# A change to a kernel

A Trainium2 kernel in raw Bass. Each change is traced through the code before it is run; then its result is given, and at the end why.

## The inputs

From the reference program:

~~~python
D_MODEL = 1024
BATCH = 1
SEQ = 128
DEPTH = 1
DEC_BATCH = 1
DEC_SEQ = 512
PAST_LEN = 128
GRID_W = 64
Q_BLOCK = 128
RMS_EPS = 1e-6
ROPE_THETA = 10000.0
N_MOD = 6
H_A = 8
KV_A = 2
HD_A = 128
H_B = 8
Q_LORA = 256
KV_LORA = 128
NOPE_B = 128
ROPE_B = 64
VD_B = 128
N_EXPERTS = 64
TOP_K = 8
N_GROUPS = 8
TOPK_GROUPS = 4
D_EXPERT = 256
D_SHARED = 256
ROUTED_SCALE = 2.5
EXPERT_BLOCK = 128
IN_SIZES = (H_A * HD_A, KV_A * HD_A, KV_A * HD_A, Q_LORA, KV_LORA, ROPE_B, D_MODEL, D_MODEL)
D_IN = H_A * HD_A + 2 * KV_A * HD_A + Q_LORA + KV_LORA + ROPE_B + 2 * D_MODEL
kernel_name = 'hybrid_gqa_mla_moe_diffusion_step'
~~~

The reference program's inputs, by name, type and shape:

~~~text
x_prompt: float32 [1, 128, 1024]
x_sample: float32 [1, 512, 1024]
c: float32 [1, 1024]
cache_gqa_k: float32 [1, 1, 2, 128, 128]
cache_gqa_v: float32 [1, 1, 2, 128, 128]
cache_mla_ckv: float32 [1, 1, 128, 128]
cache_mla_krope: float32 [1, 1, 128, 64]
c_ctx: float32 [1024]
w_mod: float32 [1, 1024, 6144]
b_mod: float32 [1, 6144]
norm1_g: float32 [1, 1024]
norm2_g: float32 [1, 1024]
w_in: float32 [1, 1024, 4032]
gqa_qn: float32 [1, 128]
gqa_kn: float32 [1, 128]
mla_qa_g: float32 [1, 256]
mla_kva_g: float32 [1, 128]
w_qb: float32 [1, 256, 1536]
w_kvb: float32 [1, 128, 2048]
mla_qn_nope: float32 [1, 128]
mla_qn_rope: float32 [1, 64]
mla_kn_nope: float32 [1, 128]
mla_kn_rope: float32 [1, 64]
w_oa: float32 [1, 1024, 1024]
w_ob: float32 [1, 1024, 1024]
w_out: float32 [1, 1024, 1024]
w_router: float32 [1, 1024, 64]
router_bias: float32 [1, 64]
w_e1: float32 [1, 64, 1024, 256]
w_e3: float32 [1, 64, 1024, 256]
w_e2: float32 [1, 64, 256, 1024]
w_s1: float32 [1, 1024, 256]
w_s3: float32 [1, 1024, 256]
w_s2: float32 [1, 256, 1024]
~~~

## The kernel

This version passes the check below. Parts that the changes do not touch are left out, as marked.

~~~python
from contextlib import ExitStack
import numpy as np
import concourse.bass as bass
from concourse import mybir
F32 = mybir.dt.float32
F32R = mybir.dt.float32r
I32 = mybir.dt.int32
ALU = mybir.AluOpType
ACT = mybir.ActivationFunctionType
AX_X = mybir.AxisListType.X
P = 128
D = 1024
SEQ, LAT, PAST = 128, 512, 128
TOK = SEQ + LAT
NT = TOK // P
KT = D // P
GRID_W = 64
EPS = 1e-6
THETA = 10000.0
N_MOD = 6
HA, KVA, HD = 8, 2, 128
HB, QL, KVL, NOPE, ROPE, VD = 8, 256, 128, 128, 64, 128
KEYS = TOK + PAST
NK = KEYS // P
NE, TOPK, NG, TOPG = 64, 8, 8, 4
FE = 256
ROUTED_SCALE = 2.5
BIG = 1e30
OVF = TOK * TOPK // P
NBLK = NE + OVF
RING = 4
C_QA, C_KA, C_VA = 0, 1024, 1280
C_CQ, C_CKV, C_KR = 1536, 1792, 1920
C_GA, C_GB = 1984, 3008
ZN = C_GA - C_KA
Z_K, Z_V, Z_CQ, Z_CKV, Z_KR = 0, 256, 512, 768, 896
# ... lines 37 to 41 left out
    def at(self, off, *shape, rows=P):
        n = int(np.prod(shape))
        t, base = (self.tensors[0], 0) if off < self.border else (self.tensors[1], self.border)
        v = t[0:rows, off - base:off - base + n]
        if len(shape) == 2:
            v = v.rearrange("p (a b) -> p a b", a=shape[0])
        if len(shape) == 3:
            v = v.rearrange("p (a b c) -> p a b c", a=shape[0], b=shape[1])
        return v
# ... lines 51 to 54 left out
def build(nc, I, O, S, ctx):
    def sb(name, shape, dt=F32):
        return ctx.enter_context(nc.sbuf_tensor(name, shape, dt))
    def sem(name):
        return ctx.enter_context(nc.semaphore(name))
    M_H, M_OA, M_OB, M_R, M_SC, M_TB = 0, 5120, 10240, 15360, 31744, 40320
    M_END = M_TB + 9728
    mem_at = -(-nc.sbuf_base // 32) * 32
    mem = Mem(sb("mem_h", [P, M_OA]), sb("mem", [P, M_END - M_OA]), M_OA)
# ... lines 64 to 71 left out
    psum = ctx.enter_context(nc.psum_tensor("psum", [P, 4096], F32))
    def bank(b, n=1):
        return psum[:, b * 512:(b + n) * 512]
# ... lines 75 to 91 left out
    SCALE_A = float(HD) ** -0.5
    SCALE_B = float(NOPE + ROPE) ** -0.5
# ... lines 94 to 126 left out
        def __init__(self, eng, s, n=0):
# ... lines 128 to 169 left out
        def _(pool):
            pool.memset(nhalf[:, :], -0.5).then_inc(s_p, 1)
            pool.memset(invlen[:, 0:2], 1.0 / HD).then_inc(s_p, 1)
            pool.memset(invlen[:, 2:3], 1.0 / QL).then_inc(s_p, 1)
            pool.memset(invlen[:, 3:4], 1.0 / KVL).then_inc(s_p, 1)
            pool.memset(invlen[:, 4:5], 1.0 / ROPE).then_inc(s_p, 1)
            pool.wait_ge(s_sqx, NT)
            pool.wait_ge(s_p, 5)
            pool.tensor_scalar(ss, ss, 1.0 / D, EPS, ALU.mult, ALU.add).then_inc(s_p, 1)
            pool.wait_ge(s_p, 6)
            pool.tensor_tensor(rstd, ss, nhalf[:, 0:NT], ALU.pow).then_inc(s_rstd, 1)
# ... lines 181 to 264 left out
    wkvb_at = -(-nc.sbuf_base // 32) * 32
# ... lines 266 to 299 left out
        def _(sp):
            for g in range(KVA):
                sp.dma_start(cache[:, g * HD:(g + 1) * HD], I["cache_gqa_k"][0, 0, g]).then_inc(s_cache, 16)
                sp.dma_start(vA[:, 1, g, :], I["cache_gqa_v"][0, 0, g]).then_inc(s_vc, 16)
            sp.dma_start(cache[:, 256:384], I["cache_mla_ckv"][0, 0]).then_inc(s_cache, 16)
            sp.dma_start(cache[:, 384:448], I["cache_mla_krope"][0, 0]).then_inc(s_cache, 16)
            sp.dma_start(kgB, I["mla_kva_g"].to_broadcast([P, KVL])).then_inc(s_cache, 16)
            sp.dma_start(wq, w_in_v[:, :, C_QA:C_KA]).then_inc(s_wq, 16)
            sp.dma_start(wkvb, I["w_kvb"][0]).then_inc(s_wkvb, 16)
            sp.wait_ge(s_zn, 1)
            for g in range(KVA):
                sp.dma_start(O["gk"][0, 0, g], zn[0][:, Z_K + g * HD:Z_K + (g + 1) * HD]).then_inc(s_out, 16)
                sp.dma_start(O["gv"][0, 0, g], vA[:, 0, g, :]).then_inc(s_out, 16)
            sp.dma_start(O["ckv"][0, 0], zn[0][:, Z_CKV:Z_CKV + KVL]).then_inc(s_out, 16)
            sp.dma_start(O["kr"][0, 0], zn[0][:, Z_KR:Z_KR + ROPE]).then_inc(s_out, 16)
            sp.wait_ge(s_out, 16 * 6)
# ... lines 316 to 379 left out
        def _(pool):
            for t in range(NT):
                pool.wait_ge(s_zm, t + 1)
                pool.tensor_scalar(ss, ss, EPS, None, ALU.add).then_inc(s_p2, 1)
                pool.wait_ge(s_p2, t + 1)
                pool.tensor_tensor(rstd, ss, nhalf[:, 0:5], ALU.pow).then_inc(s_zr, 1)
# ... lines 386 to 465 left out
    MODS = 4
# ... lines 467 to 470 left out
    PROJECT = ((0, 1), (2, 3), (4,), (), ())
    s_mrow = sem("s_mrow")
    KEY_TILES = [2, 3, 4, 5, 1]
# ... lines 474 to 478 left out
    def attend(kind, oT, kT_of, v_of):
# ... lines 480 to 482 left out
        s = {n: nc.alloc_semaphore(name=f"s_{kind}_{n}") for n in names}
        nh = HA
        NS = 2 if mla else 1
# ... lines 486 to 488 left out
                def _(sp):
                    for q, w, c in ((0, w_in_v, C_GA), (1, w_oa_v, 0)):
                        sp.dma_start(wraw[0][:, q], w[:, :, c:c + P]).then_inc(s_mwf, 16)
            else:
                @block.sync
                def _(sp):
                    sp.dma_start(modrow, I["b_mod"][:, 2 * D:6 * D].to_broadcast([2, MODS * D])).then_inc(s["br"], 16)
                    sp.dma_start(gainrow, I["norm2_g"].to_broadcast([2, D])).then_inc(s["br"], 16)
                    sp.dma_start(wmh, w_mod_v[:, :, 2 * D:2 * D + 512]).then_inc(s["wm"], 16)
                    with sp.Fori(1, nh) as h:
                        sp.wait_ge(s["M"], h)
                        sp.dma_start(wmh, w_mod_v[:, :, bass.ds(h * 512 + 2 * D, 512)]).then_inc(s["wm"], 16)
                    sp.wait_ge(s["mr"], 1)
                    sp.dma_start(S["mod_rows"].rearrange("(v y) d -> y v d", y=2),
                                 modrow.rearrange("y (v d) -> y v d", v=MODS)).then_inc(s_mrow, 16)
                    sp.wait_ge(s_mrow, 16)
# ... lines 505 to 545 left out
                def values(h, t):
                    pe.wait_ge(s["TeV"], NT * h + t + 1)
                    if t == 0:
                        pe.wait_ge(s["vh"], h + 1)
                        if not mla:
                            pe.wait_ge(s["Me"], h + 1)
                        pe.matmul(pC, vh[:, 0, :], pTc, start=True, stop=True).then_inc(s["C"], 1)
                        return
                    pe.wait_ge(s["TeA"], (NT - 1) * h + t)
                    if t == 1:
                        pe.wait_ge(s["Oe"], h + 1)
                    for j, kt in enumerate(KEY_TILES):
                        mm = pe.matmul(pO[:, (t - 1) * P:t * P], vh[:, kt, :], pT[:, j, (t - 1) * P:t * P],
                                       start=(j == 0), stop=(j == 4))
                    if t == NT - 1:
                        mm.then_inc(s["O"], 1)
# ... lines 562 to 646 left out
            def _(pool):
                ns = NT * NS
                def prep(h):
                    pool.wait_ge(s["ms"], h + 1)
                    pool.tensor_tensor(hrs[:, 0:ns], hss[:, 0:ns], nhalf[:, 0:ns], ALU.pow).then_inc(s["rs"], 1)
                def copy_v(h):
                    pool.tensor_copy(vh, v_of(h)).then_inc(s["vh"], 1)
                prep(0)
                copy_v(0)
                with pool.Fori(0, nh - 1) as h:
                    prep(h + 1)
                    pool.wait_ge(s["O"], h + 1)
                    copy_v(h + 1)
# ... lines 660 to 771 left out
    kss = [small[:, 100 + 6 * b:106 + 6 * b] for b in range(2)]
    krs = [small[:, 112 + 6 * b:118 + 6 * b] for b in range(2)]
    names = ("kv", "sq", "ss", "ms", "rs", "kn", "v", "T", "e")
    sk = {n: sem(f"s_k_{n}") for n in names}
    KV = NOPE + VD
    pKV = [psum[:, 1536 * b:1536 * (b + 1)].rearrange("p (k c) -> p k c", c=KV) for b in range(2)]
    pKT = psum[:, 3072:3072 + KEYS]
    with nc.Block() as block:
        @block.sync
        def _(sp):
            sp.dma_start(wqb, I["w_qb"][0].rearrange("(k p) n -> p k n", p=P)).then_inc(s_wqb, 16)
        @block.tensor
        def _(pe):
            pe.wait_ge(s_wkvb, 16)
            def expand(h, b, first=False):
                if not first:
                    pe.wait_ge(sk["v"], h)
                for kt in range(NK):
                    mm = pe.matmul(pKV[b][:, kt, :], ckvT[:, kt * P:(kt + 1) * P], wkvb[:, bass.ds(h * KV, KV)],
# ... lines 791 to 811 left out
        def _(act):
            def squares(h, b):
                act.wait_ge(sk["kv"], h + 1)
                act.activation(kz[b].rearrange("p (k d) -> p k d", k=NK), pKV[b][:, :, 0:NOPE], ACT.Square)\
                   .then_inc(sk["sq"], 1)
            def take_v(h, b):
                act.wait_ge(sk["kn"], h + 1)
                act.activation(vB[:, :, bass.ds(h, 1), :].rearrange("p k a d -> p k (a d)"), pKV[b][:, :, NOPE:KV],
                               ACT.Copy).then_inc(sk["v"], 1)
            act.sem_inc(sk["v"], 1)
            squares(0, 0)
            with act.Fori(0, HB // 2 - 1) as i:
                for b in range(2):
                    squares(2 * i + b + 1, 1 - b)
                    take_v(2 * i + b, b)
            squares(HB - 1, 1)
            take_v(HB - 2, 0)
            take_v(HB - 1, 1)
        @block.gpsimd
        def _(pool):
            with pool.Fori(0, HB // 2) as i:
                for b in range(2):
                    pool.wait_ge(sk["ms"], 2 * i + b + 1)
                    pool.tensor_tensor(krs[b], kss[b], nhalf[:, 0:NK], ALU.pow).then_inc(sk["rs"], 1)
# ... lines 836 to 866 left out
    HALF = TOK // 2
    def parts(name, byte):
        return nc.alloc_sbuf_tensor_at(name, [P, KT, TOK], F32R, offset=byte)
    def wparts(name, byte):
        return nc.alloc_sbuf_tensor_at(name, [P, 2, KT, P], F32R, offset=byte)
    hHi, hLo = parts("h_hi", mem_at + 4 * M_R), parts("h_lo", mem_at + 4 * M_H)
# ... lines 873 to 880 left out
    s_mw = [sem(f"s_mw{b}") for b in range(2)]
    s_wout = sem("s_wout")
    names = ("wh", "wl", "xh", "xl", "g", "mm", "sig", "x", "m")
    sg = {n: sem(f"s_g_{n}") for n in names}
    with nc.Block() as block:
        def over_chunks(eng, do):
            for phase in range(2):
                do(phase, 8 * phase, 0, 0)
                do(phase, 8 * phase + 1, 1, 1)
                with eng.Fori(1, KT // 2) as i:
                    for b in range(2):
                        do(phase, 2 * i + 8 * phase + b, 2 * i + b, b)
        @block.sync
        def _(sp):
            def load(phase, c, j, b):
                if isinstance(c, int) and c == 0:
                    return
                if not (isinstance(c, int) and c == 1):
                    sp.wait_ge(sg["mm"], c - 1)
                for q, (w, o) in enumerate((((w_in_v, C_GA), (w_oa_v, 0)), ((w_in_v, C_GB), (w_ob_v, 0)))[phase]):
                    sp.dma_start(wraw[b][:, q], w[:, :, bass.ds(j * P + o, P)]).then_inc(s_mw[b], 16)
                if isinstance(c, int) and c == 1:
                    sp.dma_start(wout, I["w_out"][0].rearrange("(k p) n -> p k n", p=P)).then_inc(s_wout, 16)
            over_chunks(sp, load)
        @block.tensor
        def _(pe):
            def chunk(phase, c, j, b):
                if not (isinstance(c, int) and c < 2):
                    pe.wait_ge(sg["m"], 2 * c - 2)
                for q, (hi, lo) in enumerate((((hHi, hLo), (oAHi, oALo)), ((hHi, hLo), (oBHi, oBLo)))[phase]):
                    pe.wait_ge(sg["wl"], 2 * c + q + 1)
                    for f in range(2):
                        cols_ = slice(f * HALF, (f + 1) * HALF)
                        out = bank(4 * b + 2 * q + f)[:, 0:HALF]
                        for k in range(KT):
                            if isinstance(c, int) and j == 0 and f == 0 and (phase == 0 or q == 1):
                                pe.wait_ge(sg["xl"], 8 * (q + phase) + k + 1)
                            pe.matmul(out, whi[b][:, q, k, :], hi[:, k, cols_], start=(k == 0), stop=False)
                            pe.matmul(out, whi[b][:, q, k, :], lo[:, k, cols_], start=False, stop=False)
                            mm = pe.matmul(out, wlo[b][:, q, k, :], hi[:, k, cols_], start=False,
                                           stop=(k == KT - 1))
                    mm.then_inc(sg["g" if q == 0 else "mm"], 1)
            over_chunks(pe, chunk)
# ... lines 924 to 962 left out
        def _(pool):
            def weights_lo(phase, c, j, b):
                for q in range(2):
                    pool.wait_ge(sg["wh"], 2 * c + q + 1)
                    pool.tensor_tensor(wlo[b][:, q, :, :], wraw[b][:, q], whi[b][:, q, :, :].bitcast(F32),
                                       ALU.subtract).then_inc(sg["wl"], 1)
            over_chunks(pool, weights_lo)
        @block.vector
        def _(dve):
            def rows_lo(n, hi, lo, raw):
                for k in range(KT):
                    dve.wait_ge(sg["xh"], 8 * n + k + 1)
                    dve.tensor_tensor(lo[:, k, :], raw[:, k, :], hi[:, k, :].bitcast(F32), ALU.subtract).then_inc(sg["xl"], 1)
            def combine(phase, c, j, b):
                if isinstance(c, int) and c == 0:
                    rows_lo(0, hHi, hLo, hT)
                    rows_lo(1, oAHi, oALo, oA)
                if isinstance(c, int) and c == 8:
                    rows_lo(2, oBHi, oBLo, oB)
                dve.wait_ge(sg["sig"], c + 1)
                dve.wait_ge(sg["mm"], c + 1)
                for f in range(2):
                    m = mT[:, bass.ds(j, 1), f * HALF:(f + 1) * HALF].rearrange("p a t -> p (a t)")
                    y = bank(4 * b + 2 + f)[:, 0:HALF]
                    if phase == 0:
                        dve.tensor_tensor(m, sig[f], y, ALU.mult).then_inc(sg["m"], 1)
                    else:
                        dve.tensor_tensor(part[f], sig[f], y, ALU.mult).then_inc(sg["x"], 1)
                if phase == 1:
                    dve.wait_ge(sg["x"], 2 * c - 14)
                    for f in range(2):
                        m = mT[:, bass.ds(j, 1), f * HALF:(f + 1) * HALF].rearrange("p a t -> p (a t)")
                        dve.tensor_tensor(m, m, part[f], ALU.add).then_inc(sg["m"], 1)
            over_chunks(dve, combine)
    modb = mem.at(M_OA, 8, D)
    h2T = hT
    x1 = mem.at(M_TB, NT, D)
    xres = [mem.at(M_TB + 5120 + 1024 * b, D) for b in range(2)]
    h2 = mem.at(M_TB + 7168, D)
# ... lines 1002 to 1018 left out
    tabs = mem.at(M_TB + 9288, NBLK + RING, 4).bitcast(I32)
    w13 = [mem.at(M_R + 6144 * ((u + 1) % RING), 2, KT, FE) for u in range(RING)]
    w2 = [mem.at(M_R + 6144 * ((u + 1) % RING) + 4096, 2, D) for u in range(RING)]
    SH = RING - 1
# ... lines 1023 to 1141 left out
        def _(act):
            for t in range(NT):
                act.wait_ge(sr["x"], 2 * t + 2)
                if t >= 1:
                    act.wait_ge(sr["hp"], t)
                    act.wait_ge(s_hp, 16 * t)
                act.activation(h2p, x1[:, t, :], ACT.Square, accum_out=RS1).then_inc(sr["sq"], 1)
                act.wait_ge(sr["h"], 2 * t + 2)
                act.activation(h2p.rearrange("q (k p) -> q k p", k=KT), h2.rearrange("q (p k) -> q k p", k=KT),
                               ACT.Copy).then_inc(sr["hp"], 1)
                act.wait_ge(sr["T"], t + 1)
                act.activation(h2T[:, 4:8, t * P:(t + 1) * P], bank(5).rearrange("p (k t) -> p k t", k=4), ACT.Copy)\
                   .then_inc(sr["teA"], 1)
                act.wait_ge(sr["lg"], t + 1)
                act.activation(sc[:, t, :], bank(6)[:, t * NE:(t + 1) * NE], ACT.Sigmoid).then_inc(sr["sc"], 1)
        @block.gpsimd
        def _(pool):
            for t in range(NT):
                pool.wait_ge(sr["sq"], t + 1)
                pool.tensor_scalar(RS1, RS1, 1.0 / D, EPS, ALU.mult, ALU.add).then_inc(sr["ms"], 1)
                pool.wait_ge(sr["ms"], t + 1)
                pool.tensor_tensor(RS2, RS1, nhalf[:, 0:1], ALU.pow).then_inc(sr["rs"], 1)
# ... lines 1164 to 1192 left out
    B0 = M_TB + 5120
    hs = mem.at(B0, FE)
    gg = mem.at(B0 + 256, FE)
    gT = mem.at(B0 + 512, 2, P)
# ... lines 1197 to 1212 left out
    s_acc = sem("s_acc")
# ... lines 1214 to 1223 left out
    s_w13 = [sem(f"s_w13_{u}") for u in range(RING)]
    s_w2 = [sem(f"s_w2_{u}") for u in range(RING)]
    w13_src = [I[n][0].rearrange("e (p k) n -> p e k n", k=KT) for n in ("w_e1", "w_e3")]
    w2_src = I["w_e2"][0].rearrange("e (f p) n -> p e f n", p=P)
    def load_w13(sp, n, u):
        for a in range(2):
            sp.dma_start(w13[u][:, a], w13_src[a][:, bass.ds(n, 1)].rearrange("p e k n -> p (e k) n"))\
              .then_inc(s_w13[u], 16)
    def load_w2(sp, n, u):
        sp.dma_start(w2[u], w2_src[:, bass.ds(n, 1)].rearrange("p e f n -> p (e f) n")).then_inc(s_w2[u], 16)
    xg = [mem.at(B0 + 768 + 1024 * b, D) for b in range(2)]
    xT = mem.at(B0 + 2816, KT, P)
    yb = [mem.at(M_OB + 2560 + 1024 * b, D) for b in range(2)]
    held = sb("held", [1, 2])
    gi = [sb(f"gi{b}", [P, 1], I32) for b in range(2)]
    si = sb("si", [P, 1], I32)
    names = ("gi", "si", "Tx", "xeV", "xeA", "u", "sl", "g", "Th", "te", "y", "yV", "yA", "z")
    se = {n: sem(f"s_e_{n}") for n in names}
    s_xg = [sem(f"s_xg{b}") for b in range(2)]
    s_sc = sem("s_sc")
    pX, pH, pG, pY = psum[:, 0:1024], bank(2), bank(3), psum[:, 2048:3072]
    def wslot(tab, n, w):
        return tab[:, bass.ds(n, 1), w:w + 1].rearrange("p n w -> p (n w)")
    with nc.Block() as block:
        @block.sync
        def _(sp):
            for u in range(SH):
                load_w13(sp, u, u)
                load_w2(sp, u, u)
            for t in range(NT - 1):
                sp.wait_ge(sh["ye"], t + 1)
                sp.dma_start(S["sums"][t * P:(t + 1) * P, :], ysh[:, t, :]).then_inc(s_acc, 16)
            sp.wait_ge(s_tsc, 16 * NT * TOPK)
            sp.dma_start(tabs[:, 0:NBLK, :], S["slots"].rearrange("(p n) w -> p n w", n=NBLK)).then_inc(s_tab, 16)
            sp.wait_ge(sh["ye"], NT)
            sp.dma_start(S["sums"][(NT - 1) * P:NT * P, :], ysh[:, NT - 1, :]).then_inc(s_acc, 16)
        @block.tensor
        def _(pe):
# ... lines 1262 to 1305 left out
        def _(act):
            def silu(t):
                act.wait_ge(sh["h"], t + 1)
                act.activation(hs, up_bank(t)[:, 0:FE], ACT.Silu).then_inc(sh["si"], 1)
            silu(0)
            for t in range(NT):
                act.wait_ge(sh["T"], t + 1)
                act.activation(gT.rearrange("p f t -> p (f t)"), bank(1)[:, 0:256], ACT.Copy).then_inc(sh["te"], 1)
                if t + 1 < NT:
                    act.wait_ge(sh["g"], t + 1)
                    silu(t + 1)
                act.wait_ge(sh["y"], t + 1)
                act.activation(ysh[:, t, :], bank(2, 2), ACT.Copy).then_inc(sh["ye"], 1)
        @block.gpsimd
        def _(pool):
            pool.wait_ge(s_tin, 16)
            for n in range(NT * TOPK):
                if n % TOPK == 0:
                    pool.wait_ge(s_k8, 2 * (n // TOPK + 1))
                pool.indirect_dma_start(out=S["slots"], out_offset=bass.IndirectOffsetOnAxis(ap=kidx[:, n:n + 1], axis=0),
                                        in_=recs[:, n, :], in_offset=None,
                                        bounds_check=P * NBLK - 1, oob_is_err=False).then_inc(s_tsc, 16)
            pool.wait_ge(s_tab, 16)
            pool.wait_ge(s_hp, 16 * NT)
            pool.wait_ge(se["z"], 2)
            for n in range(2):
                pool.tensor_copy(gi[n][:, :], wslot(tabs, n, 0)).then_inc(se["gi"], 1)
                pool.wait_ge(se["gi"], n + 1)
                pool.indirect_dma_start(out=xg[n], out_offset=None, in_=S["h2"],
                                        in_offset=bass.IndirectOffsetOnAxis(ap=gi[n][:, 0:1], axis=0),
                                        bounds_check=TOK - 1, oob_is_err=False).then_inc(s_xg[n], 16)
        @block.vector
        def _(dve):
            def product(t):
                dve.wait_ge(sh["si"], t + 1)
                if t >= 1:
                    dve.wait_ge(sh["T"], t)
                dve.tensor_tensor(gg, hs, up_bank(t)[:, FE:2 * FE], ALU.mult).then_inc(sh["g"], 1)
            chain = Chain(dve, s_rv)
            dve.wait_ge(s_hp, 16 * NT)
            select(dve, NT - 1)
            product(0)
            dve.wait_ge(s_cnt, 1)
# ... lines 1349 to 1388 left out
                    dve.tensor_scalar(ecol, ecol, float(NE - 1), None, ALU.min).then_inc(s_ec, 1)
                    chain(dve.tensor_scalar(nblk[:, :], oend[0:1, NE - 1:NE], float(NE), None, ALU.add))
            dve.wait_ge(s_k8, 2 * NT)
            for b in range(2):
                dve.memset(xg[b], 0.0).then_inc(se["z"], 1)
            dve.wait_ge(s_er, 1)
            chain(dve.tensor_copy(ove[:, :], bank(7)[0:1, 0:P]))
            for t in range(2, NT):
                product(t)
    with nc.Block() as block:
        def run(eng, step, total=None):
            for u in range(RING):
                step(u, 0, u, lambda k, u=u: None if u >= k else False)
            with eng.Fori(1, NE // RING) as i:
                for u in range(RING):
                    step(RING * i + u, i, u, lambda k: None)
            nb = eng.value_load(nblk[0:1, 0:1], min_val=NE, max_val=NBLK)
            with eng.Fori(NE // RING, NBLK // RING + 1) as i:
                with eng.If(RING * i - 3 < nb):
                    for u in range(RING):
                        n = RING * i + u
                        step(n, i, u, lambda k, n=n: n - k < nb)
            return nb
        def due(eng, cond, what):
            if cond is None:
                what()
            elif cond is not False:
                with eng.If(cond):
                    what()
        @block.sync
        def _(sp):
            def step(n, u):
                if not (isinstance(n, int) and n < SH):
                    if not (isinstance(n, int) and n < RING):
                        sp.wait_ge(se["u"], n - RING + 1)
                    load_w13(sp, n, u)
                if not (isinstance(n, int) and n <= SH):
                    if not (isinstance(n, int) and n <= RING):
                        sp.wait_ge(se["y"], n - RING)
                    load_w2(sp, n - 1, (u - 1) % RING)
# ... lines 1429 to 1450 left out
        @block.gpsimd
        def _(pool):
            pool.wait_ge(s_acc, 16 * NT)
            def hold(pool, c=0):
                pool.tensor_tensor(held[:, c:c + 1], nhalf[0:1, 0:1], nhalf[0:1, 0:1], ALU.add)
            def step(n, i, u, guard):
                first = isinstance(n, int)
                def gather():
                    if first and u < 2:
                        return
                    pool.wait_ge(se["Tx"], n - 1)
                    pool.tensor_copy(gi[u % 2][:, :], wslot(tabs, n, 0)).then_inc(se["gi"], 1)
                    pool.wait_ge(se["gi"], n + 1)
                    hold(pool)
                    pool.indirect_dma_start(out=xg[u % 2], out_offset=None, in_=S["h2"],
                                            in_offset=bass.IndirectOffsetOnAxis(ap=gi[u % 2][:, 0:1], axis=0),
                                            bounds_check=TOK - 1, oob_is_err=False).then_inc(s_xg[u % 2], 16)
                def scatter():
                    m = n - 3
                    if not (first and u == 3):
                        pool.wait_ge(s_sc, 16 * m)
                        hold(pool, 1)
                    pool.tensor_copy(si[:, :], wslot(tabs, m, 0)).then_inc(se["si"], 1)
                    pool.wait_ge(se["si"], m + 1)
                    pool.wait_ge(se["yV"], m + 1)
                    pool.wait_ge(se["yA"], m + 1)
                    hold(pool)
                    pool.indirect_dma_start(out=S["sums"], out_offset=bass.IndirectOffsetOnAxis(ap=si[:, 0:1], axis=0),
                                            in_=yb[(u - 3) % 2], in_offset=None, compute_op=ALU.add,
                                            bounds_check=TOK - 1, oob_is_err=False).then_inc(s_sc, 16)
                due(pool, guard(0), gather)
                due(pool, guard(3), scatter)
            nb = run(pool, step)
            pool.wait_ge(s_sc, nb * 16)
        @block.tensor
        def _(pe):
            def step(n, i, u, guard):
                def turn_x():
                    pe.wait_ge(s_xg[u % 2], 32 * i + 16 * (u // 2 + 1))
                    for k in range(KT):
                        tr = pe.transpose(pX[:, k * P:(k + 1) * P], xg[u % 2][:, k * P:(k + 1) * P], ident[:, :])
                    tr.then_inc(se["Tx"], 1)
                def down():
                    v = (u - 2) % RING
                    pe.wait_ge(se["te"], n - 1)
                    pe.wait_ge(s_w2[v], 16 * (i + 1 if u >= 2 else i))
                    if not (isinstance(n, int) and u == 2):
                        pe.wait_ge(se["yV"], n - 2)
                        pe.wait_ge(se["yA"], n - 2)
                    for c in range(2):
                        for f in range(2):
                            mm = pe.matmul(pY[:, c * 512:(c + 1) * 512], gT[:, f, :],
                                           w2[v][:, f, c * 512:(c + 1) * 512], start=(f == 0), stop=(f == 1))
                    mm.then_inc(se["y"], 1)
                def turn_g():
                    pe.wait_ge(se["g"], n)
                    for f in range(2):
                        tr = pe.transpose(pG[:, f * P:(f + 1) * P], gg[:, f * P:(f + 1) * P], ident[:, :])
                    tr.then_inc(se["Th"], 1)
                def up():
                    pe.wait_ge(se["xeV"], n + 1)
                    pe.wait_ge(se["xeA"], n + 1)
                    pe.wait_ge(s_w13[u], 32 * (i + 1))
                    for k in range(KT):
                        mm = pe.matmul(pH.rearrange("p (a n) -> p a n", a=2), xT[:, k, :], w13[u][:, :, k, :],
                                       start=(k == 0), stop=(k == KT - 1))
                    mm.then_inc(se["u"], 1)
                due(pe, guard(0), turn_x)
                due(pe, guard(2), down)
                due(pe, guard(1), turn_g)
                due(pe, guard(0), up)
            run(pe, step)
        @block.scalar
        def _(act):
            def step(n, i, u, guard):
                def take_x():
                    act.wait_ge(se["Tx"], n + 1)
                    act.activation(xT[:, 4:8, :].rearrange("p k t -> p (k t)"), pX[:, 512:1024], ACT.Copy)\
                       .then_inc(se["xeA"], 1)
                def take_y():
                    m = n - 2
                    act.wait_ge(se["y"], m + 1)
                    if not (isinstance(n, int) and m < 2):
                        act.wait_ge(s_sc, 16 * (m - 1))
                    act.activation(yb[u % 2][:, 512:1024], pY[:, 512:1024], ACT.Copy,
                                   scale=wslot(tabs, m, 2).bitcast(F32)).then_inc(se["yA"], 1)
                def silu():
                    act.wait_ge(se["u"], n + 1)
                    if not (isinstance(n, int) and u == 0):
                        act.wait_ge(se["g"], n)
                    act.activation(hs, pH[:, 0:FE], ACT.Silu).then_inc(se["sl"], 1)
                due(act, guard(0), take_x)
                due(act, guard(2), take_y)
                due(act, guard(0), silu)
            run(act, step)
        @block.vector
        def _(dve):
            def step(n, i, u, guard):
                def take_x():
                    dve.wait_ge(se["Tx"], n + 1)
                    dve.tensor_copy(xT[:, 0:4, :].rearrange("p k t -> p (k t)"), pX[:, 0:512]).then_inc(se["xeV"], 1)
                def take_y():
                    m = n - 2
                    dve.wait_ge(se["y"], m + 1)
                    if not (isinstance(n, int) and m < 2):
                        dve.wait_ge(s_sc, 16 * (m - 1))
                    dve.tensor_scalar(yb[u % 2][:, 0:512], pY[:, 0:512], wslot(tabs, m, 2).bitcast(F32), None,
                                      ALU.mult).then_inc(se["yV"], 1)
                def take_g():
                    dve.wait_ge(se["Th"], n)
                    dve.tensor_copy(gT.rearrange("p f t -> p (f t)"), pG[:, 0:256]).then_inc(se["te"], 1)
                def product():
                    dve.wait_ge(se["sl"], n + 1)
                    dve.tensor_tensor(gg, hs, pH[:, FE:2 * FE], ALU.mult).then_inc(se["g"], 1)
                due(dve, guard(0), take_x)
                due(dve, guard(2), take_y)
                due(dve, guard(1), take_g)
                due(dve, guard(0), product)
            run(dve, step)
    yt = mem.at(M_R, NT, D)
    s_yt = [sem(f"s_yt{t}") for t in range(NT)]
    s_cb = sem("s_cb")
    s_cc = sem("s_cc")
    s_fin = sem("s_fin")
    with nc.Block() as block:
        @block.sync
        def _(sp):
            for t in range(NT):
                sp.dma_start(yt[:, t, :], S["sums"][t * P:(t + 1) * P, :]).then_inc(s_yt[t], 16)
        @block.scalar
        def _(act):
            for t in range(NT):
                act.wait_ge(s_cc, t + 1)
                dst = O["yp"][0] if t == 0 else O["ys"][0, (t - 1) * P:t * P, :]
                act.dma_start(dst, yt[:, t, :]).then_inc(s_fin, 16)
            act.wait_ge(s_fin, 16 * NT)
        @block.vector
        def _(dve):
            for t in range(NT):
                r = yt[:, t, :]
                dve.wait_ge(s_yt[t], 16)
                dve.tensor_tensor(r, r, g2b[:, min(t, 1), :], ALU.mult).then_inc(s_cb, 1)
                dve.wait_ge(s_cb, t + 1)
                dve.tensor_tensor(r, r, x1[:, t, :], ALU.add).then_inc(s_cc, 1)
def rope_tables(width):
    t = np.arange(LAT)
    axis = width // 2
# ... lines 1598 to 1627 left out
_INS = ["x_prompt", "x_sample", "c", "cache_gqa_k", "cache_gqa_v", "cache_mla_ckv", "cache_mla_krope", "c_ctx",
# ... lines 1629 to 1631 left out
_OUTS = [("yp", (1, SEQ, D)), ("ys", (1, LAT, D)), ("gk", (1, 1, KVA, SEQ, HD)), ("gv", (1, 1, KVA, SEQ, HD)),
         ("ckv", (1, 1, SEQ, KVL)), ("kr", (1, 1, SEQ, ROPE))]
def kernel(**inputs):
# ... lines 1635 to 1638 left out
    for name, a in [(n, inputs[n]) for n in _INS] + list(constants().items()):
        a = np.ascontiguousarray(a)
        arrays[f"in_{name}"] = a
        ins[name] = nc.dram_tensor(f"in_{name}", a.shape, mybir.dt.from_np(a.dtype), kind="ExternalInput").ap()
    outs = {n: nc.dram_tensor(f"out_{n}", s, F32, kind="ExternalOutput").ap() for n, s in _OUTS}
    scratch = {
        "mod_rows": nc.dram_tensor("mod_rows", [8, D], F32, kind="Internal").ap(),
        "h2": nc.dram_tensor("h2", [TOK, D], F32, kind="Internal").ap(),
        "slots": nc.dram_tensor("slots", [P * NBLK, 4], I32, kind="Internal").ap(),
        "sums": nc.dram_tensor("sums", [TOK, D], F32, kind="Internal").ap(),
    }
    program(nc, ins, outs, scratch)
    r = run_bass_kernel_spmd(nc, [arrays], core_ids=[0])
    return tuple(r.results[0][f"out_{n}"] for n, _ in _OUTS)
~~~

## The check

Each version is built for the chip and then run in the instruction-level simulator with its race detector on. The run must end, and the outputs must be finite and agree with the reference within bounds. A version can fail by a data race, a semaphore race, a deadlock, NaN or inf, wrong values, a read of memory that it has not written, or a refusal by the build. The simulator fills memory that was never written with NaN and refuses most reads of bytes that still belong to an earlier tile.

## Change 1, to the kernel above

~~~diff
--- before.py
+++ after.py
@@ -772,7 +772,7 @@
     kss = [small[:, 100 + 6 * b:106 + 6 * b] for b in range(2)]
     krs = [small[:, 112 + 6 * b:118 + 6 * b] for b in range(2)]
     names = ("kv", "sq", "ss", "ms", "rs", "kn", "v", "T", "e")
-    sk = {n: sem(f"s_k_{n}") for n in names}
+    sk = {n: nc.alloc_semaphore(name=f"s_k_{n}") for n in names}
     KV = NOPE + VD
     pKV = [psum[:, 1536 * b:1536 * (b + 1)].rearrange("p (k c) -> p k c", c=KV) for b in range(2)]
     pKT = psum[:, 3072:3072 + KEYS]
@@ -881,7 +881,7 @@
     s_mw = [sem(f"s_mw{b}") for b in range(2)]
     s_wout = sem("s_wout")
     names = ("wh", "wl", "xh", "xl", "g", "mm", "sig", "x", "m")
-    sg = {n: sem(f"s_g_{n}") for n in names}
+    sg = {n: nc.alloc_semaphore(name=f"s_g_{n}") for n in names}
     with nc.Block() as block:
         def over_chunks(eng, do):
             for phase in range(2):
@@ -994,6 +994,8 @@
                         m = mT[:, bass.ds(j, 1), f * HALF:(f + 1) * HALF].rearrange("p a t -> p (a t)")
                         dve.tensor_tensor(m, m, part[f], ALU.add).then_inc(sg["m"], 1)
             over_chunks(dve, combine)
+    nc.clear_and_free_semaphores(list(sk.values()) + list(sg.values()))
+    nc.all_engine_barrier()
     modb = mem.at(M_OA, 8, D)
     h2T = hT
     x1 = mem.at(M_TB, NT, D)
@@ -1224,7 +1226,7 @@
     s_w13 = [sem(f"s_w13_{u}") for u in range(RING)]
     s_w2 = [sem(f"s_w2_{u}") for u in range(RING)]
     w13_src = [I[n][0].rearrange("e (p k) n -> p e k n", k=KT) for n in ("w_e1", "w_e3")]
-    w2_src = I["w_e2"][0].rearrange("e (f p) n -> p e f n", p=P)
+    w2_src = I["w_e2"][0].rearrange("e (p f) n -> p e f n", p=P)
     def load_w13(sp, n, u):
         for a in range(2):
             sp.dma_start(w13[u][:, a], w13_src[a][:, bass.ds(n, 1)].rearrange("p e k n -> p (e k) n"))\
@@ -1232,16 +1234,28 @@
     def load_w2(sp, n, u):
         sp.dma_start(w2[u], w2_src[:, bass.ds(n, 1)].rearrange("p e f n -> p (e f) n")).then_inc(s_w2[u], 16)
     xg = [mem.at(B0 + 768 + 1024 * b, D) for b in range(2)]
-    xT = mem.at(B0 + 2816, KT, P)
-    yb = [mem.at(M_OB + 2560 + 1024 * b, D) for b in range(2)]
+    yb = [mem.at(M_H + 4096, D), mem.at(B0 + 2816, D)]
+    def halves(name, byte, *shape):
+        return nc.alloc_sbuf_tensor_at(name, [P, *shape], F32R, offset=byte)
+    wHi13 = [halves(f"e_whi13_{b}", mem_at + 4 * o, 2, KT, FE) for b, o in enumerate((M_H, M_OA + 2048))]
+    wHi2 = [halves(f"e_whi2_{b}", mem_at + 4 * o, 2, D) for b, o in enumerate((M_OB + 1024, M_OB + 3072))]
+    ring_at = [mem_at + 4 * (M_R + 6144 * ((u + 1) % RING)) for u in range(RING)]
+    wLo13 = [halves(f"e_wlo13_{u}", ring_at[u], 2, KT, FE) for u in range(RING)]
+    wLo2 = [halves(f"e_wlo2_{u}", ring_at[u] + 4 * 4096, 2, D) for u in range(RING)]
+    xHi, xLo = halves("e_xhi", wkvb_at, KT, P), halves("e_xlo", wkvb_at + 4 * 1024, KT, P)
+    gHi, gLo = halves("e_ghi", mem_at + 4 * (B0 + 512), 2, P), halves("e_glo", mem_at + 4 * (B0 + 3840), 2, P)
     held = sb("held", [1, 2])
     gi = [sb(f"gi{b}", [P, 1], I32) for b in range(2)]
-    si = sb("si", [P, 1], I32)
-    names = ("gi", "si", "Tx", "xeV", "xeA", "u", "sl", "g", "Th", "te", "y", "yV", "yA", "z")
+    si = [sb(f"si{b}", [P, 1], I32) for b in range(2)]
+    names = ("gi", "si", "Tx", "xh", "xl", "h13", "l13", "h2", "l2V", "l2P", "u", "sl", "g", "Th", "gh", "gl", "y", "ye",
+             "z")
     se = {n: sem(f"s_e_{n}") for n in names}
     s_xg = [sem(f"s_xg{b}") for b in range(2)]
-    s_sc = sem("s_sc")
+    s_zero = sem("s_zero")
+    s_acc0 = sem("s_acc0")
+    s_sc = [sem(f"s_sc{b}") for b in range(2)]
     pX, pH, pG, pY = psum[:, 0:1024], bank(2), bank(3), psum[:, 2048:3072]
+    sums = [S["sums"], S["sums1"]]
     def wslot(tab, n, w):
         return tab[:, bass.ds(n, 1), w:w + 1].rearrange("p n w -> p (n w)")
     with nc.Block() as block:
@@ -1250,6 +1264,9 @@
             for u in range(SH):
                 load_w13(sp, u, u)
                 load_w2(sp, u, u)
+            sp.wait_ge(s_zero, 1)
+            for t in range(NT):
+                sp.dma_start(S["sums1"][t * P:(t + 1) * P, :], xg[1]).then_inc(s_acc0, 16)
             for t in range(NT - 1):
                 sp.wait_ge(sh["ye"], t + 1)
                 sp.dma_start(S["sums"][t * P:(t + 1) * P, :], ysh[:, t, :]).then_inc(s_acc, 16)
@@ -1327,7 +1344,8 @@
                                         bounds_check=P * NBLK - 1, oob_is_err=False).then_inc(s_tsc, 16)
             pool.wait_ge(s_tab, 16)
             pool.wait_ge(s_hp, 16 * NT)
-            pool.wait_ge(se["z"], 2)
+            pool.wait_ge(se["z"], 1)
+            pool.wait_ge(s_acc0, 16 * NT)
             for n in range(2):
                 pool.tensor_copy(gi[n][:, :], wslot(tabs, n, 0)).then_inc(se["gi"], 1)
                 pool.wait_ge(se["gi"], n + 1)
@@ -1342,6 +1360,7 @@
                     dve.wait_ge(sh["T"], t)
                 dve.tensor_tensor(gg, hs, up_bank(t)[:, FE:2 * FE], ALU.mult).then_inc(sh["g"], 1)
             chain = Chain(dve, s_rv)
+            dve.memset(xg[1], 0.0).then_inc(s_zero, 1)
             dve.wait_ge(s_hp, 16 * NT)
             select(dve, NT - 1)
             product(0)
@@ -1389,21 +1408,21 @@
                     dve.tensor_scalar(ecol, ecol, float(NE - 1), None, ALU.min).then_inc(s_ec, 1)
                     chain(dve.tensor_scalar(nblk[:, :], oend[0:1, NE - 1:NE], float(NE), None, ALU.add))
             dve.wait_ge(s_k8, 2 * NT)
-            for b in range(2):
-                dve.memset(xg[b], 0.0).then_inc(se["z"], 1)
+            dve.memset(xg[0], 0.0).then_inc(se["z"], 1)
             dve.wait_ge(s_er, 1)
             chain(dve.tensor_copy(ove[:, :], bank(7)[0:1, 0:P]))
             for t in range(2, NT):
                 product(t)
     with nc.Block() as block:
-        def run(eng, step, total=None):
-            for u in range(RING):
-                step(u, 0, u, lambda k, u=u: None if u >= k else False)
-            with eng.Fori(1, NE // RING) as i:
+        LAST = NE // RING - 1
+        def run(eng, step):
+            for n in range(2 * RING):
+                step(n, n // RING, n % RING, lambda k, n=n: None if n >= k else False)
+            with eng.Fori(2, LAST) as i:
                 for u in range(RING):
                     step(RING * i + u, i, u, lambda k: None)
             nb = eng.value_load(nblk[0:1, 0:1], min_val=NE, max_val=NBLK)
-            with eng.Fori(NE // RING, NBLK // RING + 1) as i:
+            with eng.Fori(LAST, NBLK // RING + 1) as i:
                 with eng.If(RING * i - 3 < nb):
                     for u in range(RING):
                         n = RING * i + u
@@ -1451,12 +1470,13 @@
         @block.gpsimd
         def _(pool):
             pool.wait_ge(s_acc, 16 * NT)
+            pool.wait_ge(s_acc0, 16 * NT)
             def hold(pool, c=0):
                 pool.tensor_tensor(held[:, c:c + 1], nhalf[0:1, 0:1], nhalf[0:1, 0:1], ALU.add)
             def step(n, i, u, guard):
                 first = isinstance(n, int)
                 def gather():
-                    if first and u < 2:
+                    if first and n < 2:
                         return
                     pool.wait_ge(se["Tx"], n - 1)
                     pool.tensor_copy(gi[u % 2][:, :], wslot(tabs, n, 0)).then_inc(se["gi"], 1)
@@ -1465,25 +1485,35 @@
                     pool.indirect_dma_start(out=xg[u % 2], out_offset=None, in_=S["h2"],
                                             in_offset=bass.IndirectOffsetOnAxis(ap=gi[u % 2][:, 0:1], axis=0),
                                             bounds_check=TOK - 1, oob_is_err=False).then_inc(s_xg[u % 2], 16)
+                def lo_w2():
+                    v = (u - 2) % RING
+                    pool.wait_ge(se["h2"], n - 1)
+                    pool.tensor_tensor(wLo2[v][:, 1, :], w2[v][:, 1, :], wHi2[v % 2][:, 1, :].bitcast(F32),
+                                       ALU.subtract).then_inc(se["l2P"], 1)
                 def scatter():
-                    m = n - 3
-                    if not (first and u == 3):
-                        pool.wait_ge(s_sc, 16 * m)
+                    m, b = n - 3, (u - 3) % 2
+                    if not (first and m < 2):
+                        pool.wait_ge(s_sc[b], 32 * i + 16 * ((u - 3) // 2))
                         hold(pool, 1)
-                    pool.tensor_copy(si[:, :], wslot(tabs, m, 0)).then_inc(se["si"], 1)
+                    pool.tensor_copy(si[b][:, :], wslot(tabs, m, 0)).then_inc(se["si"], 1)
                     pool.wait_ge(se["si"], m + 1)
-                    pool.wait_ge(se["yV"], m + 1)
-                    pool.wait_ge(se["yA"], m + 1)
+                    pool.wait_ge(se["ye"], m + 1)
                     hold(pool)
-                    pool.indirect_dma_start(out=S["sums"], out_offset=bass.IndirectOffsetOnAxis(ap=si[:, 0:1], axis=0),
-                                            in_=yb[(u - 3) % 2], in_offset=None, compute_op=ALU.add,
-                                            bounds_check=TOK - 1, oob_is_err=False).then_inc(s_sc, 16)
+                    pool.indirect_dma_start(out=sums[b], out_offset=bass.IndirectOffsetOnAxis(ap=si[b][:, 0:1], axis=0),
+                                            in_=yb[b], in_offset=None, compute_op=ALU.add,
+                                            bounds_check=TOK - 1, oob_is_err=False).then_inc(s_sc[b], 16)
                 due(pool, guard(0), gather)
+                due(pool, guard(2), lo_w2)
                 due(pool, guard(3), scatter)
             nb = run(pool, step)
-            pool.wait_ge(s_sc, nb * 16)
+            pool.wait_ge(s_sc[0], (nb + 1) // 2 * 16)
+            pool.wait_ge(s_sc[1], nb // 2 * 16)
         @block.tensor
         def _(pe):
+            def thrice(out, xh, xl, wh, wl, first, last):
+                pe.matmul(out, xh, wh, start=first, stop=False)
+                pe.matmul(out, xl, wh, start=False, stop=False)
+                return pe.matmul(out, xh, wl, start=False, stop=last)
             def step(n, i, u, guard):
                 def turn_x():
                     pe.wait_ge(s_xg[u % 2], 32 * i + 16 * (u // 2 + 1))
@@ -1492,15 +1522,16 @@
                     tr.then_inc(se["Tx"], 1)
                 def down():
                     v = (u - 2) % RING
-                    pe.wait_ge(se["te"], n - 1)
-                    pe.wait_ge(s_w2[v], 16 * (i + 1 if u >= 2 else i))
-                    if not (isinstance(n, int) and u == 2):
-                        pe.wait_ge(se["yV"], n - 2)
-                        pe.wait_ge(se["yA"], n - 2)
+                    pe.wait_ge(se["gl"], n - 1)
+                    pe.wait_ge(se["l2V"], n - 1)
+                    pe.wait_ge(se["l2P"], n - 1)
+                    if not (isinstance(n, int) and n == 2):
+                        pe.wait_ge(se["ye"], n - 2)
                     for c in range(2):
+                        cs = slice(c * 512, (c + 1) * 512)
                         for f in range(2):
-                            mm = pe.matmul(pY[:, c * 512:(c + 1) * 512], gT[:, f, :],
-                                           w2[v][:, f, c * 512:(c + 1) * 512], start=(f == 0), stop=(f == 1))
+                            mm = thrice(pY[:, cs], gHi[:, f, :], gLo[:, f, :], wHi2[v % 2][:, f, cs], wLo2[v][:, f, cs],
+                                        f == 0, f == 1)
                     mm.then_inc(se["y"], 1)
                 def turn_g():
                     pe.wait_ge(se["g"], n)
@@ -1508,12 +1539,11 @@
                         tr = pe.transpose(pG[:, f * P:(f + 1) * P], gg[:, f * P:(f + 1) * P], ident[:, :])
                     tr.then_inc(se["Th"], 1)
                 def up():
-                    pe.wait_ge(se["xeV"], n + 1)
-                    pe.wait_ge(se["xeA"], n + 1)
-                    pe.wait_ge(s_w13[u], 32 * (i + 1))
+                    pe.wait_ge(se["xl"], 2 * n + 2)
+                    pe.wait_ge(se["l13"], 2 * n + 2)
                     for k in range(KT):
-                        mm = pe.matmul(pH.rearrange("p (a n) -> p a n", a=2), xT[:, k, :], w13[u][:, :, k, :],
-                                       start=(k == 0), stop=(k == KT - 1))
+                        mm = thrice(pH.rearrange("p (a n) -> p a n", a=2), xHi[:, k, :], xLo[:, k, :],
+                                    wHi13[u % 2][:, :, k, :], wLo13[u][:, :, k, :], k == 0, k == KT - 1)
                     mm.then_inc(se["u"], 1)
                 due(pe, guard(0), turn_x)
                 due(pe, guard(2), down)
@@ -1522,52 +1552,88 @@
             run(pe, step)
         @block.scalar
         def _(act):
+            def hi_w13(n, i, u):
+                act.wait_ge(s_w13[u], 32 * (i + 1))
+                for a in range(2):
+                    act.activation(wHi13[u % 2][:, a], w13[u][:, a], ACT.Copy).then_inc(se["h13"], 1)
             def step(n, i, u, guard):
                 def take_x():
                     act.wait_ge(se["Tx"], n + 1)
-                    act.activation(xT[:, 4:8, :].rearrange("p k t -> p (k t)"), pX[:, 512:1024], ACT.Copy)\
-                       .then_inc(se["xeA"], 1)
+                    for h in range(2):
+                        act.activation(xHi[:, 4 * h:4 * h + 4, :].rearrange("p k t -> p (k t)"),
+                                       pX[:, 512 * h:512 * (h + 1)], ACT.Copy).then_inc(se["xh"], 1)
+                def next_w13():
+                    if not (isinstance(n, int) and n == 0):
+                        act.wait_ge(se["u"], n)
+                    hi_w13(n + 1, i + (u + 1) // RING, (u + 1) % RING)
                 def take_y():
                     m = n - 2
                     act.wait_ge(se["y"], m + 1)
                     if not (isinstance(n, int) and m < 2):
-                        act.wait_ge(s_sc, 16 * (m - 1))
-                    act.activation(yb[u % 2][:, 512:1024], pY[:, 512:1024], ACT.Copy,
-                                   scale=wslot(tabs, m, 2).bitcast(F32)).then_inc(se["yA"], 1)
+                        act.wait_ge(s_sc[u % 2], 32 * i + 16 * ((u - 2) // 2))
+                    act.activation(yb[u % 2], pY, ACT.Copy, scale=wslot(tabs, m, 2).bitcast(F32)).then_inc(se["ye"], 1)
+                def take_g():
+                    act.wait_ge(se["Th"], n)
+                    if not (isinstance(n, int) and n < 2):
+                        act.wait_ge(se["y"], n - 1)
+                    act.activation(gHi[:, :, :].rearrange("p f t -> p (f t)"), pG[:, 0:256], ACT.Copy)                       .then_inc(se["gh"], 1)
+                def hi_w2():
+                    act.wait_ge(s_w2[u], 16 * (i + 1))
+                    if not (isinstance(n, int) and n < 2):
+                        act.wait_ge(se["y"], n - 1)
+                    act.activation(wHi2[u % 2][:, :, :], w2[u], ACT.Copy).then_inc(se["h2"], 1)
                 def silu():
                     act.wait_ge(se["u"], n + 1)
-                    if not (isinstance(n, int) and u == 0):
+                    if not (isinstance(n, int) and n == 0):
                         act.wait_ge(se["g"], n)
                     act.activation(hs, pH[:, 0:FE], ACT.Silu).then_inc(se["sl"], 1)
                 due(act, guard(0), take_x)
+                due(act, guard(-1), next_w13)
                 due(act, guard(2), take_y)
+                due(act, guard(1), take_g)
+                due(act, guard(0), hi_w2)
                 due(act, guard(0), silu)
+            act.wait_ge(s_acc, 16 * NT)
+            hi_w13(0, 0, 0)
             run(act, step)
         @block.vector
         def _(dve):
+            def lo_w13(n, u):
+                for a in range(2):
+                    dve.wait_ge(se["h13"], 2 * n + a + 1)
+                    dve.tensor_tensor(wLo13[u][:, a], w13[u][:, a], wHi13[u % 2][:, a].bitcast(F32), ALU.subtract)                       .then_inc(se["l13"], 1)
             def step(n, i, u, guard):
                 def take_x():
-                    dve.wait_ge(se["Tx"], n + 1)
-                    dve.tensor_copy(xT[:, 0:4, :].rearrange("p k t -> p (k t)"), pX[:, 0:512]).then_inc(se["xeV"], 1)
-                def take_y():
-                    m = n - 2
-                    dve.wait_ge(se["y"], m + 1)
-                    if not (isinstance(n, int) and m < 2):
-                        dve.wait_ge(s_sc, 16 * (m - 1))
-                    dve.tensor_scalar(yb[u % 2][:, 0:512], pY[:, 0:512], wslot(tabs, m, 2).bitcast(F32), None,
-                                      ALU.mult).then_inc(se["yV"], 1)
+                    for h in range(2):
+                        dve.wait_ge(se["xh"], 2 * n + h + 1)
+                        dve.tensor_tensor(xLo[:, 4 * h:4 * h + 4, :].rearrange("p k t -> p (k t)"),
+                                          pX[:, 512 * h:512 * (h + 1)],
+                                          xHi[:, 4 * h:4 * h + 4, :].bitcast(F32).rearrange("p k t -> p (k t)"),
+                                          ALU.subtract).then_inc(se["xl"], 1)
+                def next_w13():
+                    lo_w13(n + 1, (u + 1) % RING)
                 def take_g():
-                    dve.wait_ge(se["Th"], n)
-                    dve.tensor_copy(gT.rearrange("p f t -> p (f t)"), pG[:, 0:256]).then_inc(se["te"], 1)
+                    dve.wait_ge(se["gh"], n)
+                    dve.tensor_tensor(gLo[:, :, :].rearrange("p f t -> p (f t)"), pG[:, 0:256],
+                                      gHi[:, :, :].bitcast(F32).rearrange("p f t -> p (f t)"), ALU.subtract)                       .then_inc(se["gl"], 1)
+                def lo_w2():
+                    dve.wait_ge(se["h2"], n + 1)
+                    dve.tensor_tensor(wLo2[u][:, 0, :], w2[u][:, 0, :], wHi2[u % 2][:, 0, :].bitcast(F32),
+                                      ALU.subtract).then_inc(se["l2V"], 1)
                 def product():
                     dve.wait_ge(se["sl"], n + 1)
-                    dve.tensor_tensor(gg, hs, pH[:, FE:2 * FE], ALU.mult).then_inc(se["g"], 1)
+                    dve.tensor_tensor(gg.rearrange("p (f q) -> p q f", f=2), hs.rearrange("p (q f) -> p q f", f=2),
+                                      pH[:, FE:2 * FE].rearrange("p (q f) -> p q f", f=2), ALU.mult)\
+                       .then_inc(se["g"], 1)
                 due(dve, guard(0), take_x)
-                due(dve, guard(2), take_y)
+                due(dve, guard(-1), next_w13)
                 due(dve, guard(1), take_g)
+                due(dve, guard(0), lo_w2)
                 due(dve, guard(0), product)
+            lo_w13(0, 0)
             run(dve, step)
     yt = mem.at(M_R, NT, D)
+    yt1 = mem.at(M_R + 5120, NT, D)
     s_yt = [sem(f"s_yt{t}") for t in range(NT)]
     s_cb = sem("s_cb")
     s_cc = sem("s_cc")
@@ -1576,7 +1642,8 @@
         @block.sync
         def _(sp):
             for t in range(NT):
-                sp.dma_start(yt[:, t, :], S["sums"][t * P:(t + 1) * P, :]).then_inc(s_yt[t], 16)
+                sp.dma_start(yt[:, t, :], sums[0][t * P:(t + 1) * P, :]).then_inc(s_yt[t], 16)
+                sp.dma_start(yt1[:, t, :], sums[1][t * P:(t + 1) * P, :]).then_inc(s_yt[t], 16)
         @block.scalar
         def _(act):
             for t in range(NT):
@@ -1588,9 +1655,11 @@
         def _(dve):
             for t in range(NT):
                 r = yt[:, t, :]
-                dve.wait_ge(s_yt[t], 16)
+                dve.wait_ge(s_yt[t], 32)
+                dve.tensor_tensor(r, r, yt1[:, t, :], ALU.add).then_inc(s_cb, 1)
+                dve.wait_ge(s_cb, 2 * t + 1)
                 dve.tensor_tensor(r, r, g2b[:, min(t, 1), :], ALU.mult).then_inc(s_cb, 1)
-                dve.wait_ge(s_cb, t + 1)
+                dve.wait_ge(s_cb, 2 * t + 2)
                 dve.tensor_tensor(r, r, x1[:, t, :], ALU.add).then_inc(s_cc, 1)
 def rope_tables(width):
     t = np.arange(LAT)
@@ -1646,6 +1715,7 @@
         "h2": nc.dram_tensor("h2", [TOK, D], F32, kind="Internal").ap(),
         "slots": nc.dram_tensor("slots", [P * NBLK, 4], I32, kind="Internal").ap(),
         "sums": nc.dram_tensor("sums", [TOK, D], F32, kind="Internal").ap(),
+        "sums1": nc.dram_tensor("sums1", [TOK, D], F32, kind="Internal").ap(),
     }
     program(nc, ins, outs, scratch)
     r = run_bass_kernel_spmd(nc, [arrays], core_ids=[0])
~~~

### Trace

1. The hunks in order.
 - `sk` and `sg` move to `nc.alloc_semaphore`. After the gate block come `clear_and_free_semaphores` and `all_engine_barrier`.
 - `w2_src` becomes `e (p f) n`.
 - `xT` goes and `yb` moves. New aliases: `wHi13`, `wHi2`, `wLo13`, `wLo2`, `xHi`, `xLo`, `gHi`, `gLo`. `si` and `s_sc` are doubled, and `s_zero`, `s_acc0` and `sums1` are new.
 - The shared block zeroes `xg[1]` early and copies it to `sums1`.
 - `run` peels eight static steps, and the dynamic tail starts at 60.
 - Pool, PE, ACT and DVE steps are rewritten for three-term F32R products.
 - The last block adds `yt1`. DRAM gains `sums1`.

2. Semaphore clearing. `sk` (9) and `sg` (9) are used in blocks that have ended before the clear. A barrier between blocks is already relied on: `nblk` is loaded in the expert block with no wait. The barrier after the clear separates it from new users. 18 are freed; the additions are five in `se`, one in `s_sc`, `s_zero` and `s_acc0`, 8 in all. The count of semaphores is not strained by this diff. No printed later line uses `sk` or `sg`.

3. Places in columns. `wHi13[0]` is 0..4096 and `yb[0]` 4096..5120, which fills M_H. `wHi13[1]` is 7168..11264, `wHi2[0]` 11264..13312, `wHi2[1]` 13312..15360, ending exactly at M_R. `gHi` is B0+512..768, `xg` B0+768..2816, `yb[1]` B0+2816..3840, `gLo` B0+3840..4096 = M_TB+9216, below `tabs` at M_TB+9288. `xHi` and `xLo` take 8192 bytes, the size of `wkvb` (2048 fp32 columns). No overlap among them.
 Does `g2b`, read at the end, sit under these? Its definition is left out. `modb` is 5120..13312; columns 5120..7168 are spared. The old `yb` at 12800..14848 already covered part of row 7. Nothing printed puts `g2b` under a new buffer.
 `ysh` is placed on unseen lines; ACT waits `s_acc` for `16 * NT` before its first new write, and the other new writers follow ACT through `h13`, `xh` or `h2`.

4. Early `dve.memset(xg[1])`. Bytes M_TB+6912..7936 were `xres[1]` and `h2` in the router. ACT reads `h2` into `h2p`, and the `s_hp` wait before rewriting `h2p` points to `h2p` as the DMA source. Does `h2p`, or scratch in the hidden selection lines, lie there? That is not printed; the `xg[0]` memset stays behind `s_k8`. SP waits `s_zero`, writes five tiles, and Pool waits `s_acc0` 80 before gathering into `xg[1]`. The Trainium skill says only the full increment of a DMA means the data has landed; 80 is the full total. DVE's memset is its first instruction, so SP's new wait cannot cycle.

5. w2 permutation. Partition q, part f now holds row 2q+f. `product` writes `gg[f*128+q]` from element 2q+f of `hs` and `pH`. The transpose of block f puts that on partition q. Rows match. The shared expert has its own `product` and layout.

6. Loop bounds. Static n = 0..7, Fori(2,15) gives 8..59, the guarded part 60..107. nb is at least 64, and guards are dynamic from 60. `guard(-1)` means n+1 < nb, so w13 is split only for real items. The last scatter is at n = nb+2, admitted by `RING * i - 3 < nb`.

7. Scatter counts. n=5: i=1, u=1, m=2, b=0, wait 32-16 = 16, one earlier scatter. n=7: m=4, 32, two earlier. n=8: i=2, u=0, m=5, b=1, 64-32 = 32, from m=1 and 3. ACT at n=4: m=2 waits 32-16 = 16. At n=6: 32. Each scatter waits the previous full count on its own semaphore, so increments of two scatters never mix. Final totals `(nb+1)//2` and `nb//2` count even and odd m. Whether `//` on a loaded value builds is not shown; `nb * 16` was accepted.

8. Weight ring. ACT waits `s_w13[u]` 32(i+1), writes `wHi13[u%2]`; DVE subtracts in place into `wLo13[u]`; PE waits `l13` 2n+2. SP's reload of the slot waits `u` at n-3, so up of n-4 has finished, and with it ACT and DVE. `wHi13[0]` is rewritten for item 2 in ACT step 1 after `u` reaches 1. For w2, halves 0 and 1 go to DVE and Pool after `h2`; PE waits `l2V` and `l2P`; SP waits `y`. `wHi2` reuse at item n waits `y` n-1, which covers item n-2. The PE waits removed on `s_w2` and `s_w13` are replaced through ACT.

9. x and PSUM. Transpose n into `pX` follows up n-1 in PE order, which waited `xl` 2n, after both reads. ACT rewrites `xHi` after `Tx` n+1; the skill's TensorE page states matmuls complete in program order, and ACT's earlier `silu` also waited `u`. DVE reads bank 0 while ACT reads bank 1, after `xh`. `pG`: `turn_g` follows `down`, which waited `gl`. `pH`: up n follows `g` n. `pY`: `down` waits `ye` n-2.

10. g side. `take_g` waits `Th` n and `y` n-1, so `gHi` of item n-2 is consumed; `gLo` follows `gh`. `product` n rewrites `gg` after `sl` n+1, and ACT passed `Th` n earlier in that step. `yb` reuse is gated by `s_sc`.

11. Cycle check at a middle step n.
 - PE `turn_x` needs the gather, which needs `Tx` n-1.
 - PE `down` n-2 needs `gl` n-1 (DVE step n-1), `l2P` n-1 (Pool step n), `ye` n-2 (ACT step n-1).
 - Pool step n passes the gather and then needs `h2` n-1, from ACT step n-2; its prior scatter n-4 needs `ye` n-3.
 - ACT `next_w13` needs `u` n, already issued; `take_y` n-2 needs `down`; `take_g` needs `turn_g`, which needs `g` n.
 - `hi_w2` n needs SP step n+1, whose waits are `u` n-2 and `y` n-3. Every edge goes back in time; no cycle.

12. Start. ACT splits item 0 before the loop, DVE `lo_w13(0, 0)` follows. Items 0..2 of both weights are preloaded. w13[3] is loaded at SP step 3 with no wait; ACT asks for it in step 2. This closes.

13. Operands. F32R outputs from ACT, DVE and Pool and three-term matmuls occur in the gate block. DVE subtractions have at most one PSUM input, and SBUF inputs share partition 0. Pool touches only SBUF. Each matmul writes 512 columns, one bank.

14. End. Each `s_yt[t]` gets 32 and is awaited as 32; `s_cb` goes 1, 2, 3, 4 against 2t+1 and 2t+2. `yt1` lies in ring slots whose printed loads are all consumed by PE; SP's overflow loop is not printed.

15. Weighing. No printed line yields a fault. The riskiest new access is the early zeroing of `xg[1]`, whose closure is the `s_zero` / `s_acc0` chain plus unseen placement. Lesser risks are `//` on `nb` and where `g2b` lies. The forecast is a pass.

Verdict before the run: it passes the check (chance of passing: 77 in 100).

### Result

The version passed the check.

## Why change 1 passed

A near version failed with a data race:

~~~text
RaceCondition: Single-core race (core 0)
WRITE(si) without proper synchronization with prior op READ(si) that updates s_sc0 to 16, but this WRITE only waited on s_sc0 >= 0.
Prior Instruction I-5162 :  PL DMACopy out=[dt.float32@sums_set:[[1024, 640], [1, 1024]]] in=[dt.float32@mem_h_set+4096:[[5120, 128], [1, 1024]], dt.int32@si_set:[[1, 128], [1, 1]], R[Pool_val_639_5160]] queue=qPoolDynamic mode=Copy oob_is_err=False cce_op=AluOpType.add single_packet=False ant_dge_precooked=False  update:S[s_sc0]+=16
Current Instruction I-5172 :  PL TensorCopy out=[dt.int32@si_set:[[1, 128], [1, 1]]] in=[dt.int32@mem_set+44492:[[44928, 128], [1, 1]]]  update:S[s_e_si]++1
~~~

From that version to this one:

~~~diff
--- before.py
+++ after.py
@@ -1247,5 +1247,5 @@
     held = sb("held", [1, 2])
     gi = [sb(f"gi{b}", [P, 1], I32) for b in range(2)]
-    si = sb("si", [P, 1], I32)
+    si = [sb(f"si{b}", [P, 1], I32) for b in range(2)]
     names = ("gi", "si", "Tx", "xh", "xl", "h13", "l13", "h2", "l2V", "l2P", "u", "sl", "g", "Th", "gh", "gl", "y", "ye",
              "z")
@@ -1496,9 +1496,9 @@
                         pool.wait_ge(s_sc[b], 32 * i + 16 * ((u - 3) // 2))
                         hold(pool, 1)
-                    pool.tensor_copy(si[:, :], wslot(tabs, m, 0)).then_inc(se["si"], 1)
+                    pool.tensor_copy(si[b][:, :], wslot(tabs, m, 0)).then_inc(se["si"], 1)
                     pool.wait_ge(se["si"], m + 1)
                     pool.wait_ge(se["ye"], m + 1)
                     hold(pool)
-                    pool.indirect_dma_start(out=sums[b], out_offset=bass.IndirectOffsetOnAxis(ap=si[:, 0:1], axis=0),
+                    pool.indirect_dma_start(out=sums[b], out_offset=bass.IndirectOffsetOnAxis(ap=si[b][:, 0:1], axis=0),
                                             in_=yb[b], in_offset=None, compute_op=ALU.add,
                                             bounds_check=TOK - 1, oob_is_err=False).then_inc(s_sc[b], 16)
~~~

The place that could break most easily is the index tile of the accumulating scatter. Change 1 splits `s_sc` by parity, so scatter m no longer waits for scatter m-1, only for m-2 on `s_sc[b]`.

With one shared `si`, item 0 scatters at n=3 with b=0. At n=4, m=1 skips the wait under `if not (first and m < 2)`, and `tensor_copy` overwrites `si` while scatter 0 may still read it. That is the near version's message: prior I-5162 adds into `sums_set` from `mem_h_set+4096` (`yb[0]`) and updates `s_sc0` to 16; the write I-5172 waited on `s_sc0 >= 0`. The kernel before the change was protected by `pool.wait_ge(s_sc, 16 * m)`, which at m=1 asks for 16.

Here `si[b]` has the same parity as the semaphore. The first rewrite of `si[0]` is m=2 at n=5, after `s_sc[0]` reaches 32 + 16 * (-1) = 16; for `si[1]` it is m=3 at n=6, with `s_sc[1]` at 16. `sums[b]` follows the same parity, so two adds into one table stay ordered.

The deciding rule comes from the message: an indirect DMA's index read counts as open until the rewrite is properly synchronized with its completion increment. The Trainium skill likewise names the completion semaphore as the ordering a kernel author has.

On a chip. No chip run of this version is shown, and a pass in the simulator leaves that open.

The trace in hindsight. The forecast was right. Step 7 came closest: its counts (16, 32, 32; 16 and 32 for ACT) recount correctly, and its per-parity wait is the one that protects `si[b]`. It never named the `si` rewrite, and nothing tested m=1, which has no wait; step 15 put the `xg[1]` zeroing first instead.

Step 4 calls M_TB+6912..7936 bytes; by `mem.at` they are fp32 columns, and the overlap it names stands. Steps 3 and 4 rested on unseen placement (`g2b`, `ysh`, selection scratch), step 13 on the unseen ACT split in the gate block, and step 14 on SP's unprinted overflow loop. The pass settles for the simulator that `//` on `nb` builds and that the early memset and the new buffers raise no reported conflict.

To carry over. When one completion semaphore is split into two by parity, check every buffer that the DMA reads and that is rewritten later, its index tile included: double it with the same parity, or keep its rewrite ordered behind the other parity's DMA too.
